# A change to a kernel

A Trainium2 kernel in Tile for eight cores. Each change is traced through the code before it is run; then its result is given, and at the end why.

## The inputs

From the reference program:

~~~python
D_MODEL = 1024
BATCH = 1
SEQ = 1024
DEPTH = 1
N_META = 16
D_MIX = D_MODEL
D_HYENA = D_MIX // 2
D_HGRN = D_MIX - D_HYENA
HYENA_ORDER = 2
SHORT_CONV = 3
FILTER_EMB = 33
FILTER_BANDS = (FILTER_EMB - 1) // 2
FILTER_HIDDEN = 64
DECAY_TARGET = 1e-2
FAST_DECAY_PCT = 0.3
SLOW_DECAY_PCT = 1.5
HGRN_HEAD_DIM = 128
HGRN_HEADS = D_HGRN // HGRN_HEAD_DIM
CHUNK = 64
N_GROUPS = 8
EXPERTS_PER_GROUP = 8
N_EXPERTS = N_GROUPS * EXPERTS_PER_GROUP
TOP_K = 2
D_EXPERT = D_MODEL // 2
MOE_BLOCK = 128
D_HYENA_PROJ = (HYENA_ORDER + 1) * D_HYENA
D_HGRN_PROJ = 5 * D_HGRN
D_IN_PROJ = D_HYENA_PROJ + D_HGRN_PROJ
EPS = 1e-6
kernel_name = 'hymba_hyena_hgrn2_hmoe_encoder'
_drawn_inputs = setup_float32
def setup_float32(seed: int = 0) -> dict:
    key = jax.random.key(0)
    ks = jax.random.split(key, 25)
    def nrm(k, shape, scale):
        return scale * jax.random.normal(k, shape, jnp.float32)
    return {
        'x': nrm(ks[0], (BATCH, SEQ, D_MODEL), 1.0),
        'meta_tokens': nrm(ks[1], (N_META, D_MODEL), 1.0),
        'w_in': nrm(ks[2], (DEPTH, D_MODEL, D_IN_PROJ), D_MODEL ** -0.5),
        'conv_w': nrm(ks[3], (DEPTH, SHORT_CONV, D_HYENA_PROJ), SHORT_CONV ** -0.5),
        'conv_b': nrm(ks[4], (DEPTH, D_HYENA_PROJ), 0.01),
        'filt_w1': nrm(ks[5], (DEPTH, FILTER_EMB, FILTER_HIDDEN), FILTER_EMB ** -0.5),
        'filt_b1': nrm(ks[6], (DEPTH, FILTER_HIDDEN), 0.1),
        'filt_w2': nrm(ks[7], (DEPTH, FILTER_HIDDEN, FILTER_HIDDEN), FILTER_HIDDEN ** -0.5),
        'filt_b2': nrm(ks[8], (DEPTH, FILTER_HIDDEN), 0.1),
        'filt_w3': nrm(ks[9], (DEPTH, FILTER_HIDDEN, 2 * HYENA_ORDER * D_HYENA), 0.02),
        'filt_freq': 1.0 + nrm(ks[10], (DEPTH, FILTER_HIDDEN), 0.01),
        'filt_skip': nrm(ks[11], (DEPTH, HYENA_ORDER, D_HYENA), 1.0),
        'hyena_norm': 1.0 + nrm(ks[12], (DEPTH, D_HYENA), 0.01),
        'lb_fwd': nrm(ks[13], (DEPTH + 1, D_HGRN), 0.1),
        'lb_bwd': nrm(ks[14], (DEPTH + 1, D_HGRN), 0.1),
        'hgrn_norm': 1.0 + nrm(ks[15], (DEPTH, D_HGRN), 0.01),
        'w_out': nrm(ks[16], (DEPTH, D_MIX, D_MODEL), D_MIX ** -0.5),
        'norm_mix': 1.0 + nrm(ks[17], (DEPTH, D_MODEL), 0.01),
        'norm_ffn': 1.0 + nrm(ks[18], (DEPTH, D_MODEL), 0.01),
        'w_router_group': nrm(ks[19], (DEPTH, D_MODEL, N_GROUPS), D_MODEL ** -0.5),
        'w_router_expert': nrm(ks[20], (DEPTH, D_MODEL, N_GROUPS, EXPERTS_PER_GROUP), D_MODEL ** -0.5),
        'w_gate': nrm(ks[21], (DEPTH, N_EXPERTS, D_MODEL, D_EXPERT), D_MODEL ** -0.5),
        'w_up': nrm(ks[22], (DEPTH, N_EXPERTS, D_MODEL, D_EXPERT), D_MODEL ** -0.5),
        'w_down': nrm(ks[23], (DEPTH, N_EXPERTS, D_EXPERT, D_MODEL), D_EXPERT ** -0.5),
        'norm_final': 1.0 + nrm(ks[24], (D_MODEL,), 0.01),
    }
def setup_float32(seed=0):
    import zlib
    import numpy as np
    out = dict(_drawn_inputs(seed))
    spreads = {}
    factors = {'filt_freq': 4.538,
     'hyena_norm': 6.187,
     'lb_fwd': 8.0,
     'lb_bwd': 8.0,
     'hgrn_norm': 6.88,
     'norm_mix': 3.395,
     'norm_ffn': 5.099,
     'norm_final': 32.537,
     'conv_b': 2.882}
    for name, (base, spread) in spreads.items():
        noise = np.random.default_rng([zlib.crc32(name.encode()), seed]).standard_normal(out[name].shape)
        drawn = base * np.exp(spread * noise) if base else spread * noise
        out[name] = __import__('jax').numpy.asarray(drawn.astype(out[name].dtype))
    for name, factor in factors.items():
        out[name] = (out[name] * factor).astype(out[name].dtype)
    return out
def setup_inputs():
    return {k: jnp.asarray(v).astype(jnp.bfloat16) for k, v in setup_float32(0).items()}
~~~

## The kernel

This version passes the check below. Parts that the changes do not touch are left out, as marked.

~~~python
import ml_dtypes
import numpy as np
import concourse.bass as bass
from concourse import mybir
from concourse.kernels.custom_comms import mesh
F32 = mybir.dt.float32
F32R = mybir.dt.float32r
BF = mybir.dt.bfloat16
F16 = mybir.dt.float16
I32 = mybir.dt.int32
A = mybir.AluOpType
AF = mybir.ActivationFunctionType
AX = mybir.AxisListType
ALL = [list(range(8))]
EPS = 1e-6
L = 1040
NM = 16
NH = 520
KT = 5
KP = 104
N2 = 2080
NHP = 544
HSC = 64.0
TILE_OF = [c if c % 2 == 0 else 8 - c for c in range(8)]
def input_shard_spec():
    e = ("core_a", "core_b", "hbm")
    return {
        "w_gate": (None, e, None, None),
        "w_up": (None, e, None, None),
        "w_down": (None, e, None, None),
    }
def _tiles(m):
    c = m.shape[1]
    m = np.concatenate([m, np.zeros((NH, NHP - c))], 1)
    return np.ascontiguousarray(m.reshape(KT, KP, NHP).transpose(1, 0, 2).reshape(KP, KT * NHP)).astype(np.float16)
def _dft_consts():
    n = np.arange(NH, dtype=np.float64)[:, None] + 0.5
    j = np.arange(NH, dtype=np.float64)[None, :]
    js = j.copy()
    js[0, 0] = NH
    ec = np.cos(2 * np.pi * n * j / L)
    es = -np.sin(2 * np.pi * n * js / L)
    oc = np.cos(2 * np.pi * n * (j + 0.5) / L)
    os_ = -np.sin(2 * np.pi * n * (j + 0.5) / L)
    ect, est = ec.T.copy(), es.T.copy()
    ect[0] *= 0.5
    est[0] *= 0.5
    return np.stack([_tiles(m) for m in (ec, es, oc, os_, ect, est)])
def _rot_consts():
    j = np.arange(NH, dtype=np.float64)
    out = np.zeros((2, NH, 6))
    for o in range(2):
        w = 2 * np.pi * (2 * j + o) / N2 / 2
        c, s = np.cos(w), np.sin(w)
        out[o] = np.stack([c, -s, c, -s, s, c], -1)
    out[0, 0] = [1, 0, 0, -1, 0, 0]
    out *= 2.0 / N2 / HSC
    out = out.reshape(2, KT, KP, 6).transpose(2, 0, 1, 3).reshape(KP, 10, 6)
    return np.ascontiguousarray(out.transpose(0, 2, 1)).astype(np.float32)
def _filter_consts():
    f32 = np.float32
# ... lines 62 to 64 left out
    ang = (f32(2.0 * np.pi / L)) * pos[:, None] * bands[None, :]
    z = np.concatenate([t[:, None], np.cos(ang), -np.sin(ang)], axis=-1).astype(f32)
    deltas = np.abs(np.linspace(np.log(1e-2) / 1.5, np.log(1e-2) / 0.3, 512, dtype=f32))
    win = np.exp(-t[:, None] * deltas[None, :]).astype(f32)
# ... lines 69 to 75 left out
    zlo = (zt - zhi.astype(f32)).astype(ml_dtypes.bfloat16)
    return np.concatenate([zhi, zlo], 0), np.ascontiguousarray(w)
def kernel(tc, ins, outs, dbg=None):
    import contextlib
    nc = tc.nc
    pid = nc.partition_id()
    V, S, G, T = nc.vector, nc.scalar, nc.gpsimd, nc.tensor
    out = outs[0]
    def dump(name, ap):
        if dbg is not None and name in dbg:
            nc.sync.dma_start(out=dbg[name], in_=ap)
    dftc = nc.inline_tensor(_dft_consts(), "c_dft")
    rotc = nc.inline_tensor(_rot_consts(), "c_rot")
# ... lines 89 to 135 left out
    with es:
        we = es.enter_context(tc.sbuf_pool(name="we", bufs=1))
        per = es.enter_context(tc.sbuf_pool(name="per", bufs=1))
        dram = es.enter_context(tc.tile_pool(name="dram", bufs=1, space=bass.MemoryType.DRAM))
        def P(i, shape, dt, name):
            return we.tile(list(shape), dt, name=name, tag=f"P{i}")
        def D(i, shape, dt, name):
            return we.tile(list(shape), dt, name=name, tag=f"D{i}")
        def cv(t, off, shape, dt=F32):
            n = int(np.prod(shape[1:])) * (4 if dt in (F32, I32) else 2) // 4
            ap = t[:shape[0], off:off + n]
            if dt != F32:
                ap = ap.bitcast(dt)
            if len(shape) == 3:
                ap = ap.rearrange("p (a b) -> p a b", a=shape[1])
            elif len(shape) == 4:
                ap = ap.rearrange("p (a b c) -> p a b c", a=shape[1], b=shape[2])
            return ap
        xm = P(2, [128, 8, 1024], BF, "xm")
        d1 = D(1, [128, 2048], F32, "d1")
# ... lines 156 to 161 left out
        xq = cv(d3, 1024, [128, 1024], BF)
        nc.scalar.dma_start(out=xq, in_=ins["x"][0, bass.ds(pid * 128, 128), :])
        nc.scalar.dma_start(out=xme[0:NM], in_=ins["meta_tokens"][:, :])
        for j in range(8):
            off = par_ * (896 - 256 * j) + 128 * j if j < 4 else par1_ * (256 * j - 896) + (896 - 128 * j)
            (nc.sync if j % 2 == 0 else nc.scalar).dma_start(out=xm[:, j, :], in_=ins["x"][0, bass.ds(off, 128), :])
        misc = per.tile([128, 256], F32, name="misc")
        identf, flipf = misc[:, 0:128], misc[:, 128:256]
        perm = per.tile([128, 144], F32, name="perm")
        nc.sync.dma_start(out=perm[:], in_=permc[bass.ds(pid, 1)].rearrange("a p c -> p (a c)"))
        flag = per.tile([128, 8], F32, name="flag")
        nc.sync.dma_start(out=flag[:], in_=flagc[bass.ds(pid, 1)].rearrange("a p c -> p (a c)"))
        fl0, fl1, sgs, sgm, hsg, sgn = [flag[:, i:i + 1] for i in range(6)]
        gm_b = per.tile([128, 8], BF, name="gm_b")
        nc.sync.dma_start(out=gm_b[:], in_=ins["norm_mix"][0, :].rearrange("(k p) -> p k", p=128))
        nc.sync.dma_start(out=misc[:], in_=miscc[:, :])
        epst = per.tile([128, 2], F32, name="epst")
        V.memset(epst[:], EPS)
        S.activation(epst[:, 1:2], epst[:, 0:1], AF.Sqrt)
        gm = per.tile([128, 8], F32, name="gm")
        V.tensor_copy(gm[:], gm_b[:])
        identb = per.tile([128, 128], BF, name="identb")
        orx = per.tile([128, 8, 128], F32, name="orx")
        yrx = per.tile([128, 8, 64], F32, name="yrx")
        G1 = per.tile([128, 512], F32, name="G1")
        xown = per.tile([128, 1024], BF, name="xown")
# ... lines 188 to 192 left out
        def mm():
            return pm.tile([128, 512], F32, name="mm", tag="mm")
        def big():
            return pb.tile([128, 1024], F32, name="big", tag="big")
        def wload(dst, c0, n):
            nc.sync.dma_start(out=dst, in_=ins["w_in"][0, :, bass.ds(c0, n)].rearrange("(k p) c -> p k c", p=128))
        rs = hp.tile([128, 9], F32, name="rs")
        rq = hp.tile([128, 2], F32, name="rq")
        rx = hp.tile([128, 8, 1], F32, name="rx")
        V.memset(rq[:], 1.0)
        sqd = cv(d3, 512, [128, 1024], BF)
        S.activation(sqa, xq, AF.Square, accum_out=rq[:, 0:1])
        V.tensor_tensor_reduce(sqd[:NM], xme[:NM], xme[:NM], 1.0, 0.0, A.mult, A.add, accum_out=rq[:NM, 1:2])
        S.activation(rq[:], rq[:], AF.Sqrt, scale=1.0 / 1024, bias=epst[:, 0:1])
        V.reciprocal(rq[:], rq[:])
        mesh.tile_mesh_allgather_device(tc, rx[:], rq[:, 0:1], "R p f -> S p R f", replica_groups=ALL)
        rxf = rx[:].rearrange("p a b -> p (a b)")
        rxg = hp.tile([128, 8], F32, name="rxg")
# ... lines 211 to 222 left out
        cwb = hp.tile([128, 2, 4], BF, name="cwb")
        for half, (a0, a1) in enumerate(((0, 0), (512, 1024))):
            for q, c0 in enumerate((a0, a1)):
                G.dma_start(out=cwb[64 * q:64 * q + 64, half, 0:3],
                                    in_=ins["conv_w"][0, :, bass.ds(coff + c0, 64)].rearrange("a p -> p a"))
                G.dma_start(out=cwb[64 * q:64 * q + 64, half, 3:4],
                                    in_=ins["conv_b"][:, bass.ds(coff + c0, 64)].rearrange("a p -> p a"))
        cw = hp.tile([128, 2, 4], F32, name="cw")
        lbv = hp.tile([128, 2, 2], BF, name="lbv")
        for d, nm in enumerate(("lb_fwd", "lb_bwd")):
            nc.sync.dma_start(out=lbv[:, d, :], in_=ins[nm][:, bass.ds(hd * 128, 128)].rearrange("a p -> p a"))
        p3 = P(3, [128, 4160], F32, "p3")
        wg = cv(p3, 0, [128, 8, 512], BF)
        zt = cv(p3, 2048, [66, L], BF)
        fw = hp.tile([128, 2, 128], BF, name="fw")
        fb = hp.tile([128, 3], BF, name="fb")
        w3b = hp.tile([128, 2, 2, 64], BF, name="w3b")
        w3z = hp.tile([64, 2, 64], BF, name="w3z")
        for h in range(2):
            for g in range(2):
                nc.sync.dma_start(out=fw[33 * h:33 * h + 33, 0, 64 * g:64 * g + 64], in_=ins["filt_w1"][0])
                nc.sync.dma_start(out=fw[64 * h:64 * h + 64, 1, 64 * g:64 * g + 64], in_=ins["filt_w2"][0])
            for i, nm in enumerate(("filt_b1", "filt_b2", "filt_freq")):
                nc.sync.dma_start(out=fb[64 * h:64 * h + 64, i:i + 1], in_=ins[nm][:, :].rearrange("a p -> p a"))
            nc.sync.dma_start(out=w3b[64 * h:64 * h + 64, 0],
                                in_=ins["filt_w3"][0].rearrange("p (a c) -> p a c", a=4)[:, 2 * h:2 * h + 2, bass.ds(coff, 64)])
        nc.sync.dma_start(out=w3z[:], in_=ins["filt_w3"][0].rearrange("p (a c) -> p a c", a=4)[:, 2:4, bass.ds(coff, 64)])
        nc.sync.dma_start(out=zt, in_=zcc[:, :])
        nc.sync.dma_start(out=wg, in_=ins["w_in"][0, :, 3584:4096].rearrange("(k p) c -> p k c", p=128))
        dft = []
        for i in range(6):
            f = hp.tile([KP, KT, NHP], F16, name=f"dft{i}")
            nc.sync.dma_start(out=f[:], in_=dftc[i].rearrange("p (t c) -> p t c", t=KT))
            dft.append(f)
        Fec, Fes, Foc, Fos, Gec, Ges = dft
        skb = hp.tile([KP, 2, 64], BF, name="skb")
        nc.sync.dma_start(out=skb[:], in_=ins["filt_skip"][0, :, bass.ds(coff, 64)].partition_broadcast(KP))
        rot = hp.tile([KP, 6, 10], F32, name="rot")
        nc.sync.dma_start(out=rot[:], in_=rotc[:, :, :])
        msk = hp.tile([128, 128], I32, name="msk")
        nc.sync.dma_start(out=msk[:], in_=mskc[:, :])
        rstt = hp.tile([128, L], BF, name="rstt")
        nc.sync.dma_start(out=rstt[:], in_=rstc[:, :])
        nc.sync.dma_start(out=hgn, in_=ins["hgrn_norm"][0, :].partition_broadcast(128))
        def pload(name, shape, dt, src):
            t = per.tile(list(shape), dt, name=name)
            nc.sync.dma_start(out=t[:], in_=src)
            return t
        hyncb = pload("hyncb", [128, 4], BF, ins["hyena_norm"][0, :].rearrange("(k p) -> p k", p=128))
        gfin = pload("gfin", [128, 1024], BF, ins["norm_final"][:].partition_broadcast(128))
        gfc_b = pload("gfc_b", [128, 8], BF, ins["norm_ffn"][0, :].rearrange("(k p) -> p k", p=128))
        tkc = pload("tkc", [128, 5], F32, tokc[bass.ds(pid, 1)].rearrange("a p c -> p (a c)"))
        iob = pload("iob", [128, 192], BF, ioc[:, :])
        ltb = pload("ltb", [128, 256], BF, ltc[:, :])
        wrb = per.tile([128, 8, 72], BF, name="wrb")
# ... lines 278 to 287 left out
        def xrs(tl):
            for j in tl:
                np_ = 128 if j < 8 else NM
                pmat = perm[:, 0:128] if j < 8 else perm[:NM, 128:128 + NM]
                V.tensor_scalar(dg[:np_, j, 0, :np_], pmat, rs[:np_, j:j + 1], None, A.mult)
                V.scalar_tensor_tensor(dg[:np_, j, 1, :np_], pmat, rs[:np_, j:j + 1],
                                       dg[:np_, j, 0, :np_], A.mult, A.subtract)
        def xtr(tl, c0, n):
            for k in range(8):
                ps = mm() if k % 2 == 0 else big()
                for a, j in enumerate(tl):
                    np_ = 128 if j < 8 else NM
                    src = xm[:, j] if j < 8 else xme[:NM]
                    for h in range(2):
                        T.matmul(ps[:, 128 * a:128 * a + np_], src[:, 128 * k:128 * k + 128],
                                 dg[:np_, j, h, :np_], start=(h == 0), stop=(h == 1))
                S.activation(xhi[:, k, c0:c0 + n], ps[:, :n], AF.Copy, scale=gm[:, k:k + 1])
                V.scalar_tensor_tensor(xlo[:, k, c0:c0 + n], ps[:, :n], gm[:, k:k + 1], xhi[:, k, c0:c0 + n],
                                       A.mult, A.subtract)
# ... lines 307 to 310 left out
        xtr([8], 1024, NM)
        G.tensor_copy(xown[:], xm[:, bass.ds(hd * 2, 1), :].rearrange("p a c -> p (a c)"))
        V.tensor_copy(identb[:], identf)
        cwt = hp.tile([128, 2, 2], F32, name="cwt")
        V.tensor_copy(cw[:, :, 1::2], cwb[:, :, 1::2])
        V.tensor_scalar(cwt[:], cwb[:, :, 0:3:2], fl1, None, A.mult)
        V.scalar_tensor_tensor(cw[:, :, 0:3:2], cwb[:, :, 0:3:2], fl0, cwt[:, :, ::-1], A.mult, A.add)
        def proj(w, sink, meta=True):
            for c0, n in ([(1024, NM)] if meta else []) + [(0, 512), (512, 512)]:
                ps = mm()
                for k in range(8):
                    T.matmul(ps[:, :n], w[:, k, :], xhi[:, k, c0:c0 + n], start=(k == 0), stop=False)
                    T.matmul(ps[:, :n], w[:, k, :], xlo[:, k, c0:c0 + n], start=False, stop=(k == 7))
                sink(ps, c0, n)
        p4 = P(4, [128, 4, L], F32, "p4")
        pus = []
        def hysink(pt):
            def f(ps, c0, n):
                if c0 == 1024:
                    V.tensor_scalar(pt[:, 1:17], ps[:, :NM], fl0, None, A.mult)
                    V.tensor_scalar(pt[:, 1041:1057], ps[:, :NM], fl1, None, A.mult)
                else:
                    S.activation(pt[:, 17 + c0:17 + c0 + n], ps[:, :n], AF.Copy)
            return f
        for half, w in enumerate((wzz, wgg)):
            pu = D(3 + half, [128, 2116], F32, f"pu{half}")
            pus.append(pu)
            G.memset(pu[:, 0:1], 0.0)
            G.memset(pu[:, 1057:1058], 0.0)
# ... lines 340 to 342 left out
            V.scalar_tensor_tensor(u, pu[:, 1:1057], cw[:, half, 1:2], u, A.mult, A.add)
            V.scalar_tensor_tensor(p4[:, 2 + half, :], pu[:, bass.ds(par_ * 16 + 2, L)], cw[:, half, 2:3],
                                   pu[:, bass.ds(par_ * 16 + 1058, L)], A.mult, A.add)
        uw = [p4[:, 2, :], p4[:, 3, :]]
        dump("u0", uw[0])
        p2 = P(2, [128, 4160], F32, "p2f")
        fbf = hp.tile([128, 5], F32, name="fbf")
        V.tensor_copy(fbf[:, 0:3], fb[:])
        V.tensor_scalar(fbf[:, 3:5], fbf[:, 0:2], fbf[:, 2:3], None, A.mult)
        w3 = hp.tile([128, 2, 128], BF, name="w3")
# ... lines 353 to 356 left out
        MAG = 12582912.0
        def sin_mm(lhsT, rhs, i, a):
            for c0, n in ((0, 512), (512, 512), (1024, 16)):
                ps = mm()
                T.matmul(ps[:, :n], lhsT, rhs[:, c0:c0 + n], start=True, stop=True)
                S.activation(a[:, c0:c0 + n], ps[:, :n], AF.Identity, scale=fbf[:, 2:3], bias=fbf[:, 3 + i:4 + i])
            t = cv(p2, 2080, [128, L])
            V.tensor_scalar(t, a, float(1 / (2 * np.pi)), MAG, A.mult, A.add)
            V.tensor_scalar(t, t, MAG, float(-2 * np.pi), A.subtract, A.mult)
            V.tensor_tensor(a, t, a, A.add)
# ... lines 367 to 372 left out
        S.activation(h1, h1, AF.Sin, scale=0.9999999)
# ... lines 374 to 376 left out
        lbf = hp.tile([128, 4], F32, name="lbf")
# ... lines 378 to 380 left out
        lb = hp.tile([128, 3], F32, name="lb")
# ... lines 382 to 389 left out
        V.tensor_tensor(go, uw[1][:, :NH], uw[1][:, L - 1:NH - 1:-1], A.subtract)
        proj(wq, lambda ps, c0, n: S.activation(qt[:, c0:c0 + n], ps[:, :n], AF.Silu), meta=False)
        S.activation(h2, h2, AF.Sin, scale=0.9999999)
        G.tensor_copy(h2h, h2)
# ... lines 394 to 398 left out
        S.activation(lf, sig, AF.Ln, scale=lb[:, 1:2], bias=lb[:, 0:1])
        V.tensor_tensor_scan(bs, rstt[:], lf, 0.0, A.mult, A.add)
        pv = big()
        for j in range(8):
            for k in range(8):
                for h, xx in enumerate((xhi, xlo)):
                    T.matmul(pv[:, 128 * j:128 * j + 128], xx[:, k, 128 * j:128 * j + 128], wv[:, k, :],
                             start=(k == 0 and h == 0), stop=(k == 7 and h == 1))
        def tr5(src):
            b = big()
            for t in range(KT):
                T.transpose(b[:KP, 128 * t:128 * t + 128], src[:, KP * t:KP * t + KP], identf)
            return b[:KP, 0:640].rearrange("p (t c) -> p t c", t=KT)
        cvp = hp.tile([KP, 1920], F32, name="cvp")
# ... lines 413 to 428 left out
        vm = hp.tile([NM, 128], F32, name="vm")
# ... lines 430 to 436 left out
        dec = hp.tile([128, 17], F32, name="dec")
# ... lines 438 to 441 left out
        S.activation(e2, lf, AF.Exp, scale=-1.0)
# ... lines 443 to 451 left out
        skp = hp.tile([KP, 128], F32, name="skp")
        HA = hp.tile([KP, 10, 2, 128], F32, name="HA")
        HB = hp.tile([KP, 10, 2, 128], F32, name="HB")
        def filter_taps():
# ... lines 456 to 467 left out
            hb0 = hp.tile([64, 2, KP], BF, name="hb0")
# ... lines 469 to 515 left out
        def expert_load(e, i):
            egu[e] = P(i, [128, 2, 8, 512], BF, f"gu{e}")
            for h, nm in enumerate(("w_gate", "w_up")):
                nc.sync.dma_start(out=egu[e][:, h], in_=ins[nm][0, e].rearrange("(k p) f -> p k f", p=128))
            edn[e] = D(i, [128, 4, 1024], BF, f"dn{e}")
            nc.sync.dma_start(out=edn[e][:], in_=ins["w_down"][0, e].rearrange("(k p) f -> p k f", p=128))
        expert_load(0, 0)
        expert_load(1, 1)
        zb = hp.tile([128, 512], BF, name="zb")
        G.memset(zb[:], 0.0)
        po_t = po.tile([128, 1024], F32, name="po_t")
        ks, st = kst[:, 0:1024].rearrange("p (j c) -> p j c", j=8), kst[:, 1024:2048].rearrange("p (j c) -> p j c", j=8)
        ur = P(3, [128, 2, 16, 128], F32, "ur")
        UM = hp.tile([128, 128], F32, name="UM")
        def acc(reg, lhsT, rhs, last=False):
            T.matmul(reg, lhsT, rhs, start=False, stop=last, skip_group_check=True)
        def hgrn_kT():
            kTm = hp.tile([NM, 128], F32, name="kTm")
# ... lines 534 to 545 left out
            for n in range(2):
                T.matmul(po_t[:, 512 * n:512 * n + 512], zb[:, 0:128], zb[:], start=True, stop=False, skip_group_check=True)
        def hgrn_U():
            for hh in range(2):
                pss = [mm(), mm()]
                for a in range(4):
                    for o in range(2):
                        j = 4 * hh + a
                        T.matmul(pss[o][:, 128 * a:128 * a + 128], ks[64 * o:64 * o + 64, j, :], vsb[64 * o:64 * o + 64, j, :],
                                 start=True, stop=True)
                for o in range(2):
                    S.copy(ur[:, 0, 8 * hh + o:8 * hh + 8:2, :], pss[o][:].rearrange("p (a c) -> p a c", a=4))
        def hgrn_scores():
            G.memset(st, 0.0)
            for hh in range(2):
                ps = mm()
                T.matmul(ps[:], zb[:, 0:128], zb[:], start=True, stop=False, skip_group_check=True)
                for a in range(4):
                    j = 4 * hh + a
                    for sb in range(4):
                        s0 = 128 * j + 32 * sb
                        n = 64 if sb % 2 == 0 else 32
                        T.matmul(ps[32 * sb:32 * sb + 32, 128 * a + 32 * sb:128 * a + 32 * sb + n], kk[:, s0:s0 + 32],
                                 qq[:, s0:s0 + n], start=False, stop=(a == 3), skip_group_check=True)
                V.copy_predicated(st[:, 4 * hh:4 * hh + 4, :], msk[:].unsqueeze(1).to_broadcast([128, 4, 128]),
                                  ps[:].rearrange("p (a c) -> p a c", a=4))
        def hgrn_chain():
            V.tensor_scalar(ur[:, 1, 0, :], UM[:], dec[:, 0:1], None, A.mult)
            pc = hp.tile([128, 128], F32, name="pst", tag="pst", bufs=2)
            V.tensor_tensor(pc[:], ur[:, 1, 0, :], ur[:, 0, 0, :], A.add)
            for n in range(1, 16):
                sc = dec[:, n:n + 1]
                S.activation(ur[:, 1, n, :], pc[:], AF.Copy, scale=sc)
                if n < 15:
                    p = hp.tile([128, 128], F32, name="pst", tag="pst", bufs=2)
                    V.scalar_tensor_tensor(p[:], pc[:], sc, ur[:, 0, n, :], A.mult, A.add)
                    pc = p
        def hgrn_intra():
            for j in range(8):
                acc(po_t[:, 128 * j:128 * j + 128], st[:, j, :], vsb[:, j, :])
        def hgrn_inter(n0, n1):
            for n in range(n0, n1):
                hb = 64 * (n % 2)
                acc(po_t[hb:hb + 64, 128 * (n // 2):128 * (n // 2) + 128], qq[:, 64 * n:64 * n + 64], ur[:, 1, n, :],
                    last=(n == 15))
        def hgrn_out():
            p3_ = po_t[:].rearrange("p (j c) -> p j c", j=8)
            osb = p4[:, 0, 0:1024].rearrange("p (j c) -> p j c", j=8)
            fw_, bw_ = p3_[:, 0::2, :], p3_[:, ::-2, :]
            S.activation(osb[:, 0::2, :], fw_, AF.Copy, scale=fl0)
            S.activation(osb[:, 1::2, :], bw_, AF.Copy, scale=fl0)
            V.scalar_tensor_tensor(osb[:, 0::2, :], bw_, fl1, osb[:, 0::2, :], A.mult, A.add)
            V.scalar_tensor_tensor(osb[:, 1::2, :], fw_, fl1, osb[:, 1::2, :], A.mult, A.add)
            mesh.tile_mesh_alltoall_device(tc, orx[:], osb, replica_groups=ALL)
            dump("orx2", orx[:])
        p2c = P(2, [128, 4160], F32, "p2c")
# ... lines 602 to 613 left out
        def zinit(b):
            T.matmul(b[:, 0:512], zb[:KP, 0:128], zb[:KP], start=True, stop=False, skip_group_check=True)
            T.matmul(b[:, 512:640], zb[:KP, 0:128], zb[:KP, 0:128], start=True, stop=False, skip_group_check=True)
        def fwd(par, z, o):
            Fc, Fs, pc_, ps_ = ((Fec, Fes, 0, 1), (Foc, Fos, 1, 0))[par]
            b = big()
            zinit(b)
            for h in range(2):
                for fold in range(2):
                    i = 0 if fold == pc_ else 1
                    F = (Fc, Fs)[i]
                    for t in range(KT):
                        for k in range(KT):
                            T.matmul(b[:, 128 * t + 64 * i:128 * t + 64 * i + 64], F[:, k, KP * t:KP * t + 128],
                                     z[h][:, k, 64 * fold:64 * fold + 64], start=False, stop=(h == 1 and k == KT - 1),
                                     skip_group_check=True)
            sp = b[:KP, 0:640].rearrange("p (t a c) -> p t a c", t=KT, a=2)
# ... lines 631 to 638 left out
        def inv(par, b):
            if par == 0:
                zinit(b)
            for h in range(2):
                for t in range(KT):
                    for i, (F, ri) in enumerate((((Gec, 0), (Ges, 1)), ((Fos, 1), (Foc, 0)))[par]):
                        for k in range(KT):
                            T.matmul(b[:, 128 * t + 64 * i:128 * t + 64 * i + 64], F[:, k, KP * t:KP * t + 128],
                                     yhl[par][h][:, k, ri, :], start=False,
                                     stop=(par == 1 and h == 1 and k == KT - 1), skip_group_check=True)
        hgrn_kT()
# ... lines 650 to 672 left out
        psf = mm()
        for i, m_ in enumerate((identf, flipf)):
            T.matmul(psf[:], m_, orx[:, i::2, :], start=(i == 0), stop=(i == 1))
        for h in range(4):
            S.activation(ojk, psf[:, 128 * h:128 * h + 128], AF.Square, accum_out=ost[:, h:h + 1])
        S.activation(ost, ost, AF.Sqrt, scale=1.0 / 128, bias=epst[:, 0:1])
# ... lines 679 to 695 left out
        for h in range(2):
            ps = pm.tile([128, 512], BF, name="mmb", tag="mm")
# ... lines 698 to 701 left out
        ph = po.tile([128, 1024], F32, name="po_t", tag="po_t")
# ... lines 703 to 721 left out
        ps = mm()
        T.matmul(ps[:], zb[:, 0:128], zb[:], start=True, stop=False, skip_group_check=True)
        for h in range(2):
            for c in range(8):
                n0 = NM + 128 * TILE_OF[c]
                for w_, i, base, sg_ in ((wsh, 0, 0, 1), (wrv, 1, 1039 - 103, -1)):
                    for t in range(KT):
                        d = base + sg_ * 104 * t - n0
                        if d + 103 >= 0 and d < 128:
                            last_shift = T.matmul(ps[:, 64 * c:64 * c + 64], w_[:KP, 127 - d:255 - d], ysl[:, i, h, 64 * t:64 * t + 64],
                                     start=False, stop=(h == 1), skip_group_check=True)
        V.tensor_copy(ysb, ps[:].rearrange("p (c d) -> p c d", c=8))
        mesh.tile_mesh_alltoall_device(tc, yrx[:], ysb, replica_groups=ALL)
        dump("yrx", yrx[:])
        for n in range(2):
            V.tensor_tensor(hs_[:, 512 * n:512 * n + 512], ph[:, 512 * n:512 * n + 512], xown[:, 512 * n:512 * n + 512], A.add)
        mix.close()
        wk = es.enter_context(tc.sbuf_pool(name="wk", bufs=1))
# ... lines 740 to 742 left out
        def mm2(dt=F32, w=512):
            return pm.tile([128, w], dt, name="mm2", tag="mm2")
        def big2():
            return pb.tile([128, 1024], F32, name="big2", tag="big2")
        hync = wk.tile([128, 4], F32, name="hync")
        G.tensor_copy(hync[:], hyncb[:])
        gfc = wk.tile([128, 8], F32, name="gfc")
        G.tensor_copy(gfc[:], gfc_b[:])
        wr = wk.tile([128, 8, 72], F32, name="wr")
        V.tensor_tensor(wr[:], wrb[:], gfc[:].unsqueeze(2).to_broadcast([128, 8, 72]), A.mult)
        CAP, ECAP = 192, 64
        one8 = wk.tile([128, 8], F32, name="one8")
        G.memset(one8[:], 1.0)
        dum = wk.tile([128, 8], F32, name="dum")
        def preload(func, src):
            S.activation(dum[:src.shape[0], 0:1], src, func, scale=0.0, bias=epst[:src.shape[0], 0:1])
        def warm(n, after):
            with tc.issue_after(after.ins):
                d = mm2()
                for _ in range(n):
                    T.matmul(d[:], ltb[:, 0:128], gfin[:, 0:512], start=True, stop=True)
        def rstd(ss, n):
            S.activation(ss, ss, AF.Sqrt, scale=1.0 / n, bias=epst[:ss.shape[0], 0:1])
            V.reciprocal(ss, ss)
        jk = wk.tile([128, 1024], BF, name="jk")
        st_ = wk.tile([128, 16], F32, name="st_")
        yTs = [wk.tile([128, 512], BF, name=f"yT{h}") for h in range(2)]
        yf = yrx[:].rearrange("p a b -> p (a b)")
        gate_y = wk.tile([128, 512], F32, name="gate_y", tag="gd")
        gate_i = nc.sync.dma_start(out=gate_y[:, 0:8], in_=yf[:, 0:8])
        with tc.issue_after(gate_i.ins):
            expert_load(3, 2)
        warm(8, last_shift)
# ... lines 776 to 791 left out
        h2 = wk.tile([128, 1024], F32, name="h2", tag="t3")
        pay = wk.tile([128, 1024], BF, name="pay")
        pam = wk.tile([128, 24], BF, name="pam")
# ... lines 795 to 799 left out
        pall = dram.tile([1024, 1024], BF, name="pall")
        mesh.tile_mesh_allgather_device(tc, pall[:, :], pay[:], "R p f -> S (R p) f", replica_groups=ALL, stream="rows")
        S.activation(jk[:], h2[:], AF.Square, accum_out=st_[:, 5:6])
        rstd(st_[:, 5:6], 1024)
        preload(AF.Exp, st_[:, 5:6])
        ht = wk.tile([128, 8, 128], F32, name="ht", tag="t4")
# ... lines 806 to 813 left out
        lg = wk.tile([128, 72], F32, name="lg")
        V.tensor_scalar(lg[:], pl[:, 0:72], st_[:, 5:6], None, A.mult)
        dump("lg", lg[:])
        m8 = wk.tile([128, 8], F32, name="m8")
        V.max(m8[:], lg[:, 0:8])
        oh = wk.tile([128, 8], F32, name="oh")
        V.tensor_scalar(oh[:], lg[:, 0:8], m8[:, 0:1], None, A.is_equal)
        ex = wk.tile([128, 16], F32, name="ex")
        V.tensor_scalar(ex[:, 0:8], lg[:, 0:8], m8[:, 0:1], None, A.subtract)
        em = wk.tile([128, 8, 8], F32, name="em")
        V.tensor_tensor(em[:], lg[:, 8:72].rearrange("p (g e) -> p g e", g=8), oh[:].unsqueeze(2).to_broadcast([128, 8, 8]), A.mult)
        el = wk.tile([128, 8], F32, name="el")
        V.tensor_reduce(el[:], em[:].rearrange("p g e -> p e g"), AX.X, A.add)
        t8 = wk.tile([128, 8], F32, name="t8")
        V.max(t8[:], el[:])
        mk = wk.tile([128, 8], F32, name="mk")
# ... lines 830 to 844 left out
        mall = wk.tile([128, 8, 24], BF, name="mall")
        mesh.tile_mesh_allgather_device(tc, mall[:], pam[:], "R p f -> S p R f", replica_groups=ALL, stream="meta")
        mob = wk.tile([128, 8], BF, name="mob")
        V.tensor_copy(mob[:], mall[:, :, bass.ds(pid + 8, 1)].rearrange("p r a -> p (r a)"))
        inc = wk.tile([128, 8], F32, name="inc")
        V.tensor_tensor_scan(inc[:], one8[:], mob[:], 0.0, A.mult, A.add)
        exc = wk.tile([128, 8], BF, name="exc")
        V.tensor_tensor(exc[:], inc[:], mob[:], A.subtract)
        pr = mm2()
        T.matmul(pr[:, 0:8], ltb[:, 0:128], mob[:], start=True, stop=False)
        T.matmul(pr[:, 0:8], ltb[:, 128:256], exc[:], start=False, stop=True)
        rk = wk.tile([128, 8], F32, name="rk")
        V.scalar_tensor_tensor(rk[:], pr[:, 0:8], 1.0, mob[:], A.add, A.mult)
        sl_ = wk.tile([128, 8, CAP], BF, name="sl_")
        for r in range(8):
            (V if r < 6 else G).tensor_scalar(sl_[:, r, :], iob[:], rk[:, r:r + 1], None, A.is_equal)
        h2g = [wk.tile([128, 1024], BF, name=f"h2g{t}") for t in range(2)]
        for t in range(2):
            V.memset(h2g[t][:], 0.0)
        a2g = wk.tile([128, 2, 1024], BF, name="a2g", tag="t1")
        gt = wk.tile([128, 2, 24], F32, name="gt")
        G.memset(gt[:], 0.0)
        TL = ((0, 0, 128), (1, 128, 64))
        rsg = wk.tile([128, 2], F32, name="rsg")
# ... lines 869 to 874 left out
        rid = wk.tile([128, 2, 2], F32, name="rid")
        V.scalar_tensor_tensor(rid[:, 0, :], gt[:, :, 21], 32.0, gt[:, :, 22], A.mult, A.add)
        V.scalar_tensor_tensor(rid[:, 1, :], gt[:, :, 16], 32.0, gt[:, :, 17], A.mult, A.add)
        V.scalar_tensor_tensor(rid[:], gt[:, :, 18].unsqueeze(1).to_broadcast([128, 2, 2]), -4096.0, rid[:], A.mult, A.add)
        idi = wk.tile([128, 2, 2], I32, name="idi")
        V.tensor_scalar(idi[:], rid[:], 4096.0, None, A.add)
        for t, c0, np_ in TL:
            G.indirect_dma_start(out=h2g[t][:np_, :], out_offset=None, in_=pall[:, :],
                                 in_offset=bass.IndirectOffsetOnAxis(ap=idi[:np_, 0, t:t + 1], axis=0),
                                 bounds_check=1023, oob_is_err=False)
        gate_h = wk.tile([64, 8], BF, name="gate_h")
        gate_i = nc.sync.dma_start(out=gate_h[:], in_=h2g[1][0:64, 0:8])
        with tc.issue_after(gate_i.ins):
            expert_load(4, 4)
        V.tensor_tensor(rsg[:], gt[:, :, 19], gt[:, :, 20], A.add)
        for t, c0, np_ in TL:
            if t == 0:
                S.activation(a2g[:np_, t, :], h2g[t][:np_], AF.Copy, scale=rsg[:np_, t:t + 1])
            else:
                V.tensor_scalar(a2g[:np_, t, :], h2g[t][:np_], rsg[:np_, t:t + 1], None, A.mult)
        me = wk.tile([128, 2, 8], F32, name="me")
        V.tensor_scalar(me[:], gt[:, :, 0:8], 0.0, None, A.is_gt)
        meb = wk.tile([128, 2, 8], BF, name="meb")
        V.tensor_copy(meb[:], me[:])
        pr = mm2()
        T.matmul(pr[:, 0:8], ltb[:, 0:128], meb[:, 0, :], start=True, stop=True)
        T.matmul(pr[:64, 8:16], ltb[:, 128:192], meb[:, 0, :], start=True, stop=False)
        T.matmul(pr[:64, 8:16], ltb[:64, 0:64], meb[:64, 1, :], start=False, stop=True)
        re = wk.tile([128, 2, 8], F32, name="re")
        V.scalar_tensor_tensor(re[:, 0, :], pr[:, 0:8], 1.0, me[:, 0, :], A.add, A.mult)
        V.scalar_tensor_tensor(re[:64, 1, :], pr[:64, 8:16], 1.0, me[:64, 1, :], A.add, A.mult)
        se = wk.tile([128, 2, 8, 64], BF, name="se")
        sg = wk.tile([128, 2, 8, 64], BF, name="sg")
        CT = wk.tile([128, 4, CAP], BF, name="CT")
        for t, c0, np_ in TL:
            V.tensor_tensor(se[:np_, t], iob[:np_, 0:64].unsqueeze(1).to_broadcast([np_, 8, 64]),
                            re[:np_, t, :].unsqueeze(2).to_broadcast([np_, 8, 64]), A.is_equal)
            G.tensor_tensor(sg[:np_, t], se[:np_, t], gt[:np_, t, 0:8].unsqueeze(2).to_broadcast([np_, 8, 64]), A.mult)
        XT = wk.tile([128, 8, 512], BF, name="XT")
        for k in range(8):
            ps = mm2()
            for t, c0, np_ in TL:
                T.matmul(ps[:], a2g[:np_, t, 128 * k:128 * k + 128], se[:np_, t].rearrange("p e c -> p (e c)"),
                         start=(t == 0), stop=(t == 1))
            if k % 2:
                S.activation(XT[:, k, :], ps[:], AF.Copy, scale=gfc[:, k:k + 1])
            else:
                V.tensor_scalar(XT[:, k, :], ps[:], gfc[:, k:k + 1], None, A.mult)
        ind = wk.tile([128, 8, 64], BF, name="ind")
        for r in range(8):
            G.tensor_scalar(ind[:, r, 0:8], mall[:, r, 0:8], 0.0, None, A.is_gt)
        for g in range(7, -1, -1):
            G.tensor_tensor(ind[:, :, 8 * g:8 * g + 8], ind[:, :, 0:8],
                            mall[:, :, 8 + g:9 + g].to_broadcast([128, 8, 8]), A.mult)
        PIECES = ((1, 0), (0, 0), (0, 64))
        ixr = []
        for i, (t, r0) in enumerate(PIECES):
            x_ = wk.tile([128, 4, 1], I32, name=f"ixr{i}")
            mesh.tile_mesh_allgather_device(tc, x_[:], idi[r0:r0 + 64, 1, t:t + 1], "R (q p) f -> S (R p) q f", {"q": 4},
                                            replica_groups=ALL)
            ixr.append(x_)
        Ys = wk.tile([128, 4, 1024], BF, name="Ys")
        cacc = [None, None]
        for q in range(4):
            for t, c0, np_ in TL:
                psc = mm2(BF)
                T.transpose(psc[:, 0:np_], sg[:np_, t, 2 * q:2 * q + 2].rearrange("p e c -> p (e c)"), identb[:np_, :np_])
                V.tensor_copy(CT[:, q, c0:c0 + np_], psc[:, 0:np_])
        mox.close()
        pm = es.enter_context(tc.psum_pool(name="pm3", bufs=2))
        pb = es.enter_context(tc.psum_pool(name="pb3", bufs=1))
        for q in range(4):
            yb = pb.tile([128, 1024], F32, name="yb", tag="yb")
            hTs = []
            for e in (2 * q, 2 * q + 1):
                gu = egu[e]
                ps = pm.tile([128, 512], F32, name="gups", tag="gups")
                for i in range(2):
                    for m in range(4):
                        for k in range(8):
                            T.matmul(ps[:, 256 * i + 64 * m:256 * i + 64 * m + 64], gu[:, i, k, 128 * m:128 * m + 128],
                                     XT[:, k, 64 * e:64 * e + 64], start=(k == 0), stop=(k == 7))
                sl = wk.tile([128, 256], F32, name="sl", tag="sl", bufs=2)
                S.activation(sl[:], ps[:, 0:256], AF.Silu)
                hT = wk.tile([128, 4, 64], BF, name="hT", tag="hT", bufs=3)
                V.tensor_tensor(hT[:].rearrange("p m c -> p (m c)"), sl[:], ps[:, 256:512], A.mult)
                hTs.append(hT)
                if e == 7:
                    preload(AF.Sqrt, sl[:, 0:1])
            for n in range(2):
                for k in range(4):
                    for h in range(2):
                        T.matmul(yb[64 * h:64 * h + 64, 512 * n:512 * n + 512], hTs[h][:, k, :],
                                 edn[2 * q + h][:, k, 512 * n:512 * n + 512], start=(k == 0), stop=(k == 3),
                                 skip_group_check=True)
            for e in (2 * q, 2 * q + 1):
                if e < 3:
                    expert_load(5 + e, (0, 1, 3)[e])
            V.tensor_copy(Ys[:, q, 0:512], yb[:, 0:512])
            S.copy(Ys[:, q, 512:1024], yb[:, 512:1024])
            if q == 0:
                cacc = [pb.tile([128, 1024], F32, name=f"cacc{t}", tag=f"cacc{t}") for t in range(2)]
                for t, c0, np_ in TL[::-1]:
                    for n in range(2):
                        T.matmul(cacc[t][:np_, 512 * n:512 * n + 512], identb[:np_, :np_], h2g[t][:np_, 512 * n:512 * n + 512],
                                 start=True, stop=False)
            for t, c0, np_ in TL[::-1]:
                for n in range(2):
                    T.matmul(cacc[t][:np_, 512 * n:512 * n + 512], CT[:, q, c0:c0 + np_], Ys[:, q, 512 * n:512 * n + 512],
                             start=False, stop=(q == 3))
            if q == 1:
                pcn = pm.tile([128, 512], F32, name="gups", tag="gups")
                for r in range(8):
                    T.matmul(pcn[:, 0:64], ltb[:, 128:256], ind[:, r, :], start=(r == 0), stop=(r == 7))
                for r in range(8):
                    T.matmul(pcn[:, 64:72], ltb[:, 128:256], mall[:, r, 8:16], start=(r == 0), stop=(r == 7))
                cn8 = wk.tile([128, 2], F32, name="cn8")
                V.tensor_reduce(cn8[:, 0:1], pcn[:, 0:64], AX.X, A.max)
                V.tensor_reduce(cn8[:, 1:2], pcn[:, 64:72], AX.X, A.max)
                V.tensor_scalar(cn8[:, 0:1], cn8[:, 0:1], float(ECAP), None, A.is_gt)
                V.tensor_scalar(cn8[:, 1:2], cn8[:, 1:2], float(CAP), None, A.is_gt)
                ovf = wk.tile([128, 1], I32, name="ovf")
                V.tensor_tensor(ovf[:], cn8[:, 0:1], cn8[:, 1:2], A.max)
        snd = wk.tile([128, 2, 1024], BF, name="snd")
        rc0 = P(2, [128, 8, 1024], BF, "rc0")
        rc1 = P(4, [128, 4, 1024], BF, "rc1")
        rcv = [rc0[:, 0:4], rc0[:, 4:8], rc1[:]]
        prev = []
        for t, c0, np_ in TL[::-1]:
            S.activation(jk[:np_], cacc[t][:np_], AF.Square, accum_out=st_[:np_, 12 + t:13 + t])
            rstd(st_[:np_, 12 + t:13 + t], 1024)
            V.scalar_tensor_tensor(snd[:np_, t, :], cacc[t][:np_], st_[:np_, 12 + t:13 + t], gfin[:np_], A.mult, A.mult)
            for i, (t_, r0) in enumerate(PIECES):
                if t_ == t:
                    mesh.tile_mesh_allgather_device(tc, rcv[i], snd[r0:r0 + 64, t, :], "R (q p) f -> S (R p) q f", {"q": 4},
                                                    replica_groups=ALL, stream=("rows", "meta", "more")[i])
        for k in range(3):
            for q in range(4):
                i = G.indirect_dma_start(out=out[0], out_offset=bass.IndirectOffsetOnAxis(ap=ixr[k][:, q, :], axis=0),
                                         in_=rcv[k][:, q, :], in_offset=None, bounds_check=1023, oob_is_err=False)
                for p in prev:
                    tc.declare_no_dep(i.ins, p.ins, reason="distinct rows")
                prev.append(i)
        over = nc.values_load(ovf[0:1, 0:1], min_val=0, max_val=1)
        with tc.If(over > 0):
            XA = P(0, [128, 8, 1024], BF, "XA")
            gmA = wk.tile([128, 8, 9], F32, name="gmA")
            V.tensor_copy(gmA[:, :, 8:9], mall[:, :, bass.ds(pid + 8, 1)])
            V.tensor_tensor(gmA[:, :, 0:8], mall[:, :, 0:8], gmA[:, :, 8:9].to_broadcast([128, 8, 8]), A.mult)
            rsA = wk.tile([128, 8], F32, name="rsA")
            V.tensor_tensor(rsA[:], mall[:, :, 19], mall[:, :, 20], A.add)
            for r in range(8):
                ha = D(1, [128, 2, 1024], BF, "ha")
                nc.sync.dma_start(out=ha[:, 0], in_=pall[128 * r:128 * r + 128, :])
                V.tensor_scalar(ha[:, 1], ha[:, 0], rsA[:, r:r + 1], None, A.mult)
                pt = pb.tile([128, 1024], BF, name="pt", tag="cacc0")
                for k in range(8):
                    T.transpose(pt[:, 128 * k:128 * k + 128], ha[:, 1, 128 * k:128 * k + 128], identb[:])
                V.tensor_tensor(XA[:, :, 128 * r:128 * r + 128], pt[:].rearrange("p (k c) -> p k c", k=8),
                                gfc[:].unsqueeze(2).to_broadcast([128, 8, 128]), A.mult)
            YA = [P(i, [128, 4, 1024], F32, f"YA{i}") for i in (1, 2)]
            for a in YA:
                V.memset(a[:], 0.0)
            for e in range(8):
                gA = P(3, [128, 2, 8, 512], BF, f"gA{e}")
                for h, nm in enumerate(("w_gate", "w_up")):
                    nc.sync.dma_start(out=gA[:, h], in_=ins[nm][0, e].rearrange("(k p) f -> p k f", p=128))
                dA = D(0, [128, 4, 1024], BF, f"dA{e}")
                nc.sync.dma_start(out=dA[:], in_=ins["w_down"][0, e].rearrange("(k p) f -> p k f", p=128))
                for c in range(2):
                    hA = D(2, [128, 8, 512], BF, "hA")
                    for m in range(4):
                        pgu = [pm.tile([128, 512], F32, name="gups", tag="gups") for _ in range(2)]
                        for i in range(2):
                            for k in range(8):
                                T.matmul(pgu[i][:], gA[:, i, k, 128 * m:128 * m + 128], XA[:, k, 512 * c:512 * c + 512],
                                         start=(k == 0), stop=(k == 7))
                        S.activation(hA[:, 4 + m, :], pgu[0][:], AF.Silu)
                        V.tensor_tensor(hA[:, m, :], hA[:, 4 + m, :], pgu[1][:], A.mult)
                    for r in range(4):
                        py = pb.tile([128, 1024], F32, name="yb", tag="yb")
                        for n in range(2):
# ... lines 1057 to 1063 left out
            for c in range(2):
                V.tensor_copy(sA[:, 4 * c:4 * c + 4, :], YA[c][:])
            mesh.tile_mesh_alltoall_device(tc, rA[:], sA[:], replica_groups=ALL)
            oA = P(1, [128, 2, 1024], F32, "oA")
            V.tensor_copy(oA[:, 0], pay[:])
# ... lines 1069 to 1074 left out
            fA = P(2, [128, 8, 1024], BF, "fA")
            mesh.tile_mesh_allgather_device(tc, fA[:], snA[:], "R p f -> S p R f", replica_groups=ALL)
            for r in range(8):
                nc.sync.dma_start(out=out[0, 128 * TILE_OF[r]:128 * TILE_OF[r] + 128, :], in_=fA[:, r, :])
~~~

## The check

Each version is built for the chip and then run in the instruction-level simulator with its race detector on. The run must end, and the outputs must be finite and agree with the reference within bounds. A version can fail by a data race, a semaphore race, a deadlock, NaN or inf, wrong values, a read of memory that it has not written, or a refusal by the build. The simulator fills memory that was never written with NaN and refuses most reads of bytes that still belong to an earlier tile. Tile gives a tile its slot at its first write; tiles of one tag take their slots in the order in which the code first writes them, while other ready work may be reordered; a deadlock over slots is found when the kernel is built.

## Change 1, to the kernel above

~~~diff
--- before.py
+++ after.py
@@ -3,6 +3,8 @@
 import concourse.bass as bass
 from concourse import mybir
 from concourse.kernels.custom_comms import mesh
+from concourse.kernels.custom_comms.operand import DstId, remote_transfer
+from concourse.libnrt import PhysicalAddress, get_dma_mask_from_physical, logical_to_physical_core_id
 F32 = mybir.dt.float32
 F32R = mybir.dt.float32r
 BF = mybir.dt.bfloat16
@@ -926,13 +928,12 @@
         for g in range(7, -1, -1):
             G.tensor_tensor(ind[:, :, 8 * g:8 * g + 8], ind[:, :, 0:8],
                             mall[:, :, 8 + g:9 + g].to_broadcast([128, 8, 8]), A.mult)
-        PIECES = ((1, 0), (0, 0), (0, 64))
-        ixr = []
-        for i, (t, r0) in enumerate(PIECES):
-            x_ = wk.tile([128, 4, 1], I32, name=f"ixr{i}")
-            mesh.tile_mesh_allgather_device(tc, x_[:], idi[r0:r0 + 64, 1, t:t + 1], "R (q p) f -> S (R p) q f", {"q": 4},
-                                            replica_groups=ALL)
-            ixr.append(x_)
+        ixb = wk.tile([128, 8, 1], I32, name="ixb")
+        mesh.tile_mesh_allgather_device(tc, ixb[:], idi[:, 1, 0:1], "R p f -> S p R f", replica_groups=ALL)
+        ixd = dram.tile([512, 1], I32, name="ixd")
+        mesh.tile_mesh_allgather_device(tc, ixd[:, :], idi[0:64, 1, 1:2], "R p f -> S (R p) f", replica_groups=ALL)
+        ixt = wk.tile([128, 4, 1], I32, name="ixt")
+        nc.sync.dma_start(out=ixt[:], in_=ixd[:, :].rearrange("(q p) f -> p q f", p=128))
         Ys = wk.tile([128, 4, 1024], BF, name="Ys")
         cacc = [None, None]
         for q in range(4):
@@ -998,20 +999,30 @@
         snd = wk.tile([128, 2, 1024], BF, name="snd")
         rc0 = P(2, [128, 8, 1024], BF, "rc0")
         rc1 = P(4, [128, 4, 1024], BF, "rc1")
-        rcv = [rc0[:, 0:4], rc0[:, 4:8], rc1[:]]
         prev = []
         for t, c0, np_ in TL[::-1]:
             S.activation(jk[:np_], cacc[t][:np_], AF.Square, accum_out=st_[:np_, 12 + t:13 + t])
             rstd(st_[:np_, 12 + t:13 + t], 1024)
             V.scalar_tensor_tensor(snd[:np_, t, :], cacc[t][:np_], st_[:np_, 12 + t:13 + t], gfin[:np_], A.mult, A.mult)
-            for i, (t_, r0) in enumerate(PIECES):
-                if t_ == t:
-                    mesh.tile_mesh_allgather_device(tc, rcv[i], snd[r0:r0 + 64, t, :], "R (q p) f -> S (R p) q f", {"q": 4},
-                                                    replica_groups=ALL, stream=("rows", "meta", "more")[i])
-        for k in range(3):
-            for q in range(4):
-                i = G.indirect_dma_start(out=out[0], out_offset=bass.IndirectOffsetOnAxis(ap=ixr[k][:, q, :], axis=0),
-                                         in_=rcv[k][:, q, :], in_offset=None, bounds_check=1023, oob_is_err=False)
+        with tc.collective(replica_groups=ALL, shared_outs=[rc0[:], rc1[:]], sems=2) as cc:
+            for arm in tc.SwitchCoreId([mybir.EngineType.Pool], n=256):
+                me, r = int(arm) % 128, arm.logical % 8
+                first = arm.logical - r
+                def at(k):
+                    return logical_to_physical_core_id(first + k, arm.node_id_4 & 1, trn_type="TRN2")
+                masks = [get_dma_mask_from_physical(at(k), at(0)) for k in range(8)]
+                to = PhysicalAddress.from_phys(at(0))
+                pieces = ((snd[0:64, 1, :], rc1[64 * (r % 2):64 * (r % 2) + 64, r // 2, :]), (snd[:, 0, :], rc0[:, r, :]))
+                for i, (src_, dst_) in enumerate(pieces):
+                    cc.remote_dma_fused([remote_transfer(dst_ids=[DstId(rid=to.rid, pnc=to.pnc)], dma_engine_mask=masks[r],
+                                                         remote_sem=cc.sems[i].sem, src=src_, dst=dst_)])
+                if r == 0:
+                    for i, rc in enumerate((rc1, rc0)):
+                        cc.wait_inc(cc.sems[i], sum(m.bit_count() for m in masks), acquire=[rc[:]])
+        for rc, ix, nq in ((rc1, ixt, 4), (rc0, ixb, 8)):
+            for q in range(nq):
+                i = G.indirect_dma_start(out=out[0], out_offset=bass.IndirectOffsetOnAxis(ap=ix[:, q, :], axis=0),
+                                         in_=rc[:, q, :], in_offset=None, bounds_check=1023, oob_is_err=False)
                 for p in prev:
                     tc.declare_no_dep(i.ins, p.ins, reason="distinct rows")
                 prev.append(i)
~~~

### Trace

1. The hunks, in order.
   - Imports: `DstId, remote_transfer` and three physical-address helpers.
   - Index exchange: three gathers into `ixr0..2` become one gather into `ixb` [128,8,1] I32, one gather into DRAM tile `ixd` [512,1], and a sync-queue load into `ixt` [128,4,1].
   - Result exchange: three gathers from `snd` into slices of `rc0` (tag P2) and `rc1` (tag P4) become one `tc.collective` with two semaphores. It holds a `SwitchCoreId` on Pool with two `remote_dma_fused` calls per arm and a `wait_inc` pair under `if r == 0`.
   - Scatter: 3 × 4 indirect DMAs become 4 from `rc1` with `ixt`, then 8 from `rc0` with `ixb`. `rcv` and `PIECES` go.

2. New names. `PIECES`, `ixr` and `rcv` are read nowhere else in the printed lines: every old use is in a replaced line. `ixb` and `ixd` are written by mesh gathers, and `ixt` by `nc.sync.dma_start(out=ixt[:], in_=ixd...)`. That load follows a remote write to a DRAM tile. The kernel already relies on that pattern with `pall`, which is gathered and then read by an indirect DMA, and Tile tracks the access to `ixd` in the same way. SBUF space does not grow: `ixb` is 32 bytes and `ixt` 16 bytes per partition, while three 16-byte tiles leave.

3. Do the row indices still match the rows?
   - Large piece: `ixb[p, r]` is core r's `idi[p, 1, 0]`, and `rc0[:, r, :]` receives core r's `snd[:, 0, :]`, so partition p pairs with p.
   - Small piece: `ixd` row 64R+p holds core R's `idi[p,1,1]`, and `ixt[p', q] = ixd[128q+p']`.
   - For r=0, rows 0..63 give q=0, p'=0..63, and the data goes to `rc1[0:64, 0]`. For r=5, rows 320..383 give q=2, p'=64..127, and the data goes to `rc1[64:128, 2]`. For r=7, rows 448..511 give q=3, p'=64..127, and the data goes to `rc1[64:128, 3]`.
   - All three agree. The eight writers name disjoint regions of `rc0` and of `rc1`, so no two of them collide. Empty slots have index 4096 or more from `V.tensor_scalar(idi[:], rid[:], 4096.0, ...)` unless column 18 cancels it, and `bounds_check=1023, oob_is_err=False` skips them.

4. Are the sends ordered after their data? `snd[0:64, 1, :]` and `snd[:, 0, :]` are written by the two `scalar_tensor_tensor` instructions of the TL loop, t=1 and then t=0. Both stand before the collective in program order, and `src=src_` is a tracked access, so Tile puts a wait before the send. The destination is other memory on core 0. `shared_outs=[rc0[:], rc1[:]]` is the line that hands the receive tiles to the collective, whose ready signals cover the earlier users of P2 and P4. Those users are expert 3's and expert 4's gate/up weights, loaded by `expert_load(3, 2)` and `expert_load(4, 4)`.

5. Which core receives? In every arm `to = PhysicalAddress.from_phys(at(0))`, and `DstId(rid=to.rid, pnc=to.pnc)` is the only destination. For r=0 the destination is core 0 itself. For r=3 it is core 0, writing `rc0[:,3]` and `rc1[64:128,1]` there. For r=7 it is core 0, writing `rc0[:,7]` and `rc1[64:128,3]`. No arm names core 1 to core 7 as a destination. The old gather had `R ... -> S`, which delivered every row to every core.

6. Semaphore counts. Core 0 waits for `sum(m.bit_count() for m in masks)` on each of two semaphores, one per piece. Each sender uses `masks[r]`, and all eight senders contribute once per semaphore. The Trainium skill says a DMA's participating engines each post a strongly ordered +1 after their data. A total over every sender's engines is therefore reached only when all of them have landed, if the remote form posts one per mask bit. The printed lines do not show the body of `remote_transfer`, so that count is taken as intended. The two semaphores are separate, so the small piece cannot fill the large piece's count.

7. Can any core hang? Cores 1 to 7 skip `wait_inc`, and no increment is aimed at their semaphores, so neither side is left short there. Core 0's wait depends on seven senders, none of which waits on core 0 except for the ready signal. No cycle appears.

8. What do cores 1 to 7 then do? The scatter loop stands outside the switch and outside any `if`: `for rc, ix, nq in ((rc1, ixt, 4), (rc0, ixb, 8))`. Each core runs twelve `G.indirect_dma_start(... in_=rc[:, q, :] ...)`.
   - On core 0 the first trip reads `rc1[:, 0]`, written by senders 0 and 1 and acquired by `wait_inc(..., acquire=[rc[:]])`. The fifth trip reads `rc0[:, 0]`, and the last reads `rc0[:, 7]`.
   - On core 3 the first trip reads `rc1[:, 0]` of its own SBUF. Is anything written there under that name? `rc1` appears in `shared_outs`, as `dst_` of a transfer whose target is core 0, and under `if r == 0`. None of these moves bytes into core 3.

9. What is in those bytes? Tag P4 last held `gu4`, written by `expert_load(4, 4)` with 16 KiB per partition, and `rc1` takes 8 KiB of that slot. Tag P2 last held `gu3`, also 16 KiB, and `rc0` takes all 16 KiB. On core 3 the first scatter therefore reads bytes whose last writer was the load of an earlier tile. `ixt` and `ixb` are gathered on every core, so valid indices exist there and the DMA really sources those rows. The bounds check filters index values and not the source contents, so it does not close this.

10. Might a declaration close it? `shared_outs` gives Tile a writer for scheduling, so the build has no unwritten-tile complaint to raise. At run time the simulator judges bytes, and it refuses most reads of bytes still belonging to an earlier tile. Whether the collective marks `shared_outs` as overwritten on cores that receive nothing is not shown by the printed lines. If it does, cores 1 to 7 scatter weight values into their own `out`. Whether those copies are compared is also unprinted.

11. Remaining places. Pool neighbours: the indirect DMAs follow the switch on the Pool queue, and on core 0 they follow the acquiring waits. The pairs freed by `tc.declare_no_dep` write distinct rows, as step 3 supports. The overflow branch reuses P2 and P1 after the scatters, tracked by Tile as before. No PSUM bank is touched by the change.

12. Weighing. Layout, index pairing, core 0's wait totals and the order of the sends all hold on the printed lines. The one open fault is that seven cores scatter from `rc1` and `rc0` with nothing delivered into them. It is met on every schedule, first at the `rc1` scatter with q=0. The forecast is a refused read of another tile's bytes. A pass remains possible if the collective's declared outputs count as fresh on every core and only core 0's output is judged.

Verdict before the run: it reads memory that it has not written, or goes out of bounds (chance of passing: 30 in 100).

### Result

The version read memory that it had not written, or went out of bounds.

~~~text
concourse.bass_interp.WorkerFailure: Worker process crashed during simulation: 3 (exit code 1), 6 (exit code 1), 7 (exit code 1), 8 (exit code 1)
Worker 3 raised RuntimeError: Attempt to read data for sbuf tensor rc1_3372 (id: 179) accessed memory that's potentially conflicting with
- gu4_2555 (line 143, id: 140)
(The other workers' errors are in this exception's `raised`, and on stderr.)
~~~

## Trying a fix

Steps 8 and 9 found it: worker 3 reads `rc1_3372`, whose bytes still belong to `gu4_2555`, allocated by helper `P` at line 143. The scatter needs a guard for the core that receives, since `at(0)` is the only destination.

~~~diff
--- before.py
+++ after.py
@@ -1020,11 +1020,12 @@
                     for i, rc in enumerate((rc1, rc0)):
                         cc.wait_inc(cc.sems[i], sum(m.bit_count() for m in masks), acquire=[rc[:]])
-        for rc, ix, nq in ((rc1, ixt, 4), (rc0, ixb, 8)):
-            for q in range(nq):
-                i = G.indirect_dma_start(out=out[0], out_offset=bass.IndirectOffsetOnAxis(ap=ix[:, q, :], axis=0),
-                                         in_=rc[:, q, :], in_offset=None, bounds_check=1023, oob_is_err=False)
-                for p in prev:
-                    tc.declare_no_dep(i.ins, p.ins, reason="distinct rows")
-                prev.append(i)
+        with tc.If(pid < 1):
+            for rc, ix, nq in ((rc1, ixt, 4), (rc0, ixb, 8)):
+                for q in range(nq):
+                    i = G.indirect_dma_start(out=out[0], out_offset=bass.IndirectOffsetOnAxis(ap=ix[:, q, :], axis=0),
+                                             in_=rc[:, q, :], in_offset=None, bounds_check=1023, oob_is_err=False)
+                    for p in prev:
+                        tc.declare_no_dep(i.ins, p.ins, reason="distinct rows")
+                    prev.append(i)
         over = nc.values_load(ovf[0:1, 0:1], min_val=0, max_val=1)
         with tc.If(over > 0):
~~~

With the guard only core 0 reads `rc1` and `rc0`, after the counts that its arm announced; cores 1 to 7 skip all twelve scatters, so no stale `gu4` or `gu3` byte is sourced. The chief risk is that cores 1 to 7 now leave `out` unwritten, which fails if every core's copy is judged. A wrong send count or the comparison on `pid` could also show. The design with one receiver favours a pass slightly. Chance of passing: 57 in 100.

The patched version passed the check.

The pass confirms that guarding the scatter removes the refused read; the patched version was not run on a chip. It cures the fault: cores 1 to 7 no longer read `rc1` or `rc0` there. Those cores leave `out` unwritten unless the overflow branch runs, so the check likely does not judge their copies. The price is that Tile schedules the guarded scatters as one unit, which nothing outside can interleave with. The index exchange still fills `ixb` and `ixt` on all eight cores.

## Why change 1 failed

The deciding rule is the checker's: most reads of bytes still belonging to an earlier tile are refused, the scatter's read of `rc1` among them. `shared_outs` is no write on a core that receives nothing. Before the change, the gathers with `R (q p) f -> S (R p) q f` filled the receive tiles on every core.

From the code, a chip would scatter old weight bytes on those seven cores, with core 0's receive unaffected (the failing version was not run on a chip).

The trace in hindsight. The forecast was right. Steps 5, 8 and 9 decided it. One slip: step 7 says core 0's wait "depends on seven senders", but the sum runs over `masks` for `range(8)`, so it is eight, core 0's own send included. Step 6's count rested on an unseen transfer body, as it said; the patched version leaves that count as it was and passes. Step 10's doubt is settled: `shared_outs` does not make the bytes fresh on a core that receives nothing. The patched version delivers no rows to cores 1 to 7 either, so step 12's doubt about which cores' `out` is judged likely resolves to core 0's alone.

To carry over. When an all-gather is replaced by sends to one core, check every read of the receive tiles that still runs on all cores, and find which instruction writes those bytes on the cores that receive nothing.
